# A change to a kernel

A Trainium2 kernel in raw Bass. Each change is traced through the code before it is run; then its result is given, and at the end why.

## The inputs

From the reference program:

~~~python
D_MODEL = 2048
BATCH = 1
SEQ = 256
DEPTH = 1
F32 = jnp.float32
MIX_WIDTH = D_MODEL
N_MIXERS = 4
GROUP_WIDTH = MIX_WIDTH // N_MIXERS
SWA_HEADS = 8
SWA_KV_HEADS = 2
SWA_HEAD_DIM = GROUP_WIDTH // SWA_HEADS
WINDOW = 128
SWA_BLOCK = 128
CONV_CH = GROUP_WIDTH
CONV_WIDTH = 31
MLA_HEADS = 4
MLA_Q_LORA = 512
MLA_KV_LORA = 256
MLA_NOPE = 128
MLA_ROPE = 64
MLA_V = GROUP_WIDTH // MLA_HEADS
MLA_QBLK = 128
ROPE_THETA = 10000.0
SSM_CH = GROUP_WIDTH
SSM_GROUP_IN = 16
SSM_GROUPS = SSM_CH // SSM_GROUP_IN
SSM_STATE = 64
DT_MIN = 0.001
DT_MAX = 0.1
REL_BUCKETS = 32
REL_MAX_DIST = 128
MEM_TOKENS = 256
XA_HEADS = 4
XA_HEAD_DIM = 128
N_EXPERT_GROUPS = 4
EXPERTS_PER_GROUP = 8
N_EXPERTS = N_EXPERT_GROUPS * EXPERTS_PER_GROUP
EXPERT_TOPK = 2
EXPERT_FF = 512
EXPERT_BLOCK = 256
NORM_EPS = 1e-6
NEG_INF = -1e30
IN_WIDTH = sum(IN_SPLITS)
kernel_name = 'hybrid_parallel_heads_hmoe_trunk'
~~~

The reference program's inputs, by name, type and shape:

~~~text
x: float32 [1, 256, 2048]
mem: float32 [1, 256, 2048]
rel_bias: float32 [32, 8]
ln_mix_g: float32 [1, 2048]
w_in: float32 [1, 2048, 3136]
swa_qn_g: float32 [1, 64]
swa_kn_g: float32 [1, 64]
swa_sinks: float32 [1, 8]
conv_dw_w: float32 [1, 31, 512]
conv_dw_b: float32 [1, 512]
conv_ln_g: float32 [1, 512]
conv_ln_b: float32 [1, 512]
conv_pw_w: float32 [1, 512, 512]
conv_pw_b: float32 [1, 512]
mla_qa_g: float32 [1, 512]
mla_kva_g: float32 [1, 256]
mla_wq_b: float32 [1, 512, 768]
mla_wkv_b: float32 [1, 256, 1024]
mla_qn_nope_g: float32 [1, 128]
mla_qn_rope_g: float32 [1, 64]
mla_kn_nope_g: float32 [1, 128]
mla_kn_rope_g: float32 [1, 64]
ssm_a_re: float32 [1, 32, 64]
ssm_a_im: float32 [1, 32, 64]
ssm_log_dt: float32 [1, 32]
ssm_b_re: float32 [1, 32, 64, 16]
ssm_b_im: float32 [1, 32, 64, 16]
ssm_c_re: float32 [1, 32, 16, 64]
ssm_c_im: float32 [1, 32, 16, 64]
ssm_d: float32 [1, 512]
ssm_glu_w: float32 [1, 512, 512]
ssm_glu_b: float32 [1, 512]
mix_out_g: float32 [1, 2048]
w_out: float32 [1, 2048, 2048]
ln_cross_g: float32 [1, 2048]
mem_ln_g: float32 [1, 2048]
xa_wq: float32 [1, 2048, 512]
xa_wk: float32 [1, 2048, 512]
xa_wv: float32 [1, 2048, 512]
xa_qn_g: float32 [1, 128]
xa_kn_g: float32 [1, 128]
xa_wo: float32 [1, 512, 2048]
ln_moe_g: float32 [1, 2048]
moe_w_group: float32 [1, 2048, 4]
moe_b_group: float32 [1, 4]
moe_w_expert: float32 [1, 2048, 32]
moe_b_expert: float32 [1, 32]
moe_w_gate: float32 [1, 32, 2048, 512]
moe_w_up: float32 [1, 32, 2048, 512]
moe_w_down: float32 [1, 32, 512, 2048]
~~~

## The kernel

This version passes the check below. Parts that the changes do not touch are left out, as marked.

~~~python
from contextlib import ExitStack
import numpy as np
import concourse.bass as bass
from concourse import mybir
F32 = mybir.dt.float32
F32R = mybir.dt.float32r
I32 = mybir.dt.int32
U32 = mybir.dt.uint32
ALU = mybir.AluOpType
ACT = mybir.ActivationFunctionType
AX = mybir.AxisListType
P = 128
T = 256
TT = T // P
D = 2048
# ... lines 16 to 100 left out
    for tt in range(TT):
        t += [f"cT{tt}{q}" for q in range(4)] + [f"xq{tt}"]
    for tt in range(TT):
        t += [f"qxT{tt}", f"xl{tt}0", f"xl{tt}1"]
    for tt in range(TT):
        t += [f"xp{tt}0", f"xp{tt}1", f"xo{tt}"] + [f"co{n}{tt}" for n in range(4)]
    for tt in range(TT):
# ... lines 108 to 126 left out
LAST_USE = {"u": "u1", "za": "za1", "zg": "zg1", "cq": "cq1", "ckv": "ckv1", "sq": "sq1", "skv": "skv1",
            "wqb": "mq11", "wkvb": "mkv11", "xv": "xv1", "glu": "glu1", "xk": "xk1", "pw": "pw1", "wo0": "wo01",
            "wo1": "wo11", "wo2": "wo21", "wo3": "wo31", "xq": "xq1"}
# ... lines 130 to 144 left out
SEMS = [
    "psum_filled", "psum_drained", "act_order", "dve_order", "pool_order",
    "const_in", "bias_in", "x_in0", "x_in1", "params_in", "ssm_in", "gain_in", "rows_in", "mem_in", "mem1_in",
    "mem_gain_in", "cross_gain_in", "moe_gain_in", "router_in", "dist_out", "band_in", "x2_out",
    "zeroed", "mean_sq", "xn", "step_size", "lam_in", "lam_out", "ssm_lam", "ssm_b", "ssm_c", "scan_done", "gate_th",
    "conv_done", "cq_n", "ckv_n", "mq_n", "mkv_n", "sq_n", "mem_sq", "mem_n", "gelu_in", "gelu_th", "gelu",
    "ml_max", "ml_exp", "ml_p", "sl_max", "sl_exp", "sl_p", "glu_o", "kx_n", "og_sq", "og_n", "conv_x", "conv_sq",
    "conv_y", "conv_th", "conv_z", "c_sq", "c_n", "qx_n", "xl_max", "xl_exp", "xl_p", "m_sq", "m_n", "g_max",
# ... lines 153 to 156 left out
def trunk(nc, inp, const_d, bucket_d, out):
    ctx = ExitStack()
    with ctx:
        def sb(name, shape, dt=F32, stack=ctx):
            return stack.enter_context(nc.sbuf_tensor(name, shape, dt))
# ... lines 162 to 173 left out
        X = sb("x_tok", [P, TT, D])
# ... lines 175 to 192 left out
        XN = sb("xn_tok", [P, D], stack=front)
# ... lines 194 to 213 left out
        L0, L1 = scr[:, 0:2048], scr[:, 7168:9216]
# ... lines 215 to 224 left out
        XNO = flat(OT[:, 0:8, :])
        xn_of = [XN[:, :], XNO]
# ... lines 227 to 252 left out
        RB = XN
# ... lines 254 to 260 left out
        GU = X[0:S2, 0, 0:1024]
        TH = X[:, 0, 1024:1024 + 4 * SLOTS]
        H2 = X[:, 0, 1280:1280 + 4 * SLOTS]
        YS = X[0:S2, 1, :]
# ... lines 265 to 267 left out
        def wait_task(eng, name):
            eng.wait_ge(s["psum_drained"], TASK_NO[name] + 1)
        def wait_filled(eng, name):
            eng.wait_ge(s["psum_filled"], TASK_NO[name] + 1)
        class Steps:
            def __init__(self, eng, order):
                self.eng, self.order, self.count = eng, order, {}
            def sent(self, ins, sem=None):
                sem = sem or self.order
                self.count[sem] = self.count.get(sem, 0) + 1
                ins.then_inc(s[sem], 1)
                return sem, self.count[sem]
            def link(self, ins, sem=None):
                sem, n = self.sent(ins, sem)
                self.eng.wait_ge(s[sem], n)
        def col(name, c=0):
            return PR[:, TAPS + ROW[name] + c:TAPS + ROW[name] + c + 1]
        in_w = inp["w_in"][0].rearrange("(p k) n -> p k n", k=KD)
        def piece_source(key):
            g, q = key
            if g in IN_COLS:
                a, n = IN_COLS[g]
                return in_w[:, 4 * q:4 * q + 4, a:a + n], 4, n
            if g in ("xv", "xk", "xq"):
                w = inp[{"xv": "xa_wv", "xk": "xa_wk", "xq": "xa_wq"}[g]][0]
                return w.rearrange("(p k) n -> p k n", k=KD)[:, 4 * q:4 * q + 4, :], 4, 512
            if g in ("glu", "pw"):
                w = inp[{"glu": "ssm_glu_w", "pw": "conv_pw_w"}[g]][0]
                return w.rearrange("(k p) n -> p k n", p=P), 4, 512
            if g == "wqb":
                w = inp["mla_wq_b"][0].rearrange("(p k) n -> p k n", k=4)
                return w[:, :, 384 * q:384 * q + 384], 4, 384
            if g == "wkvb":
                return inp["mla_wkv_b"][0].rearrange("(p k) n -> p k n", k=2), 2, 1024
            if g == "co":
                w = inp["xa_wo"][0].rearrange("(k p) n -> p k n", p=P)
                return w[:, :, 512 * q:512 * q + 512], 4, 512
            n = int(g[2:])
            w = inp["w_out"][0].rearrange("(k p) n -> p k n", p=P)
            return w[:, 4 * q:4 * q + 4, 512 * n:512 * n + 512], 4, 512
        def piece_view(key):
            _, k, n = piece_source(key)
            a = (PIECE_NO[key] % FRONT_RING) * PIECE
            return ring[:, a:a + k * n].rearrange("p (k n) -> p k n", k=k)
        def moe_source(e, q):
            if q < 8:
                w = inp["moe_w_gate" if q < 4 else "moe_w_up"][0].rearrange("e (p k) n -> p e k n", k=KD)
                return w[:, e, 4 * (q % 4):4 * (q % 4) + 4, :]
            w = inp["moe_w_down"][0].rearrange("e (p k) n -> p e k n", k=4)
            return w[:, e, :, 512 * (q - 8):512 * (q - 8) + 512]
        def moe_slot(q):
            a = MOE_SLOT[q] * PIECE
            return ring[:, a:a + PIECE]
        front_uses = [len([n for n in range(NP) if n % FRONT_RING == i]) if i < FRONT_RING else 0
                      for i in range(RING)]
        block = ctx.enter_context(nc.Block())
        @block.sync
        def _(sp):
            def sp_load(dst, src, sem):
                sp.dma_start(dst, src).then_inc(s[sem], 16)
            sp.dma_start(X[:, 0, :], inp["x"][0, 0:P, :]).then_inc(s["x_in0"], 16)
            sp.dma_start(GB[:, :], inp["ln_mix_g"].to_broadcast([P, D])).then_inc(s["gain_in"], 16)
            sp.dma_start(X[:, 1, :], inp["x"][0, P:T, :]).then_inc(s["x_in1"], 16)
            for i, key in enumerate(PIECES):
                if i >= FRONT_RING:
                    wait_filled(sp, LAST_USE[PIECES[i - FRONT_RING][0]])
                src, _, _ = piece_source(key)
                sp.dma_start(piece_view(key), src).then_inc(slot_in[i % FRONT_RING], 16)
                if key == ("u", 3):
                    for r, name in enumerate(("ssm_a_re", "ssm_a_im")):
                        sp_load(SR[:, r, :], inp[name][0].rearrange("(j g) n -> j (g n)", g=2), "ssm_in")
                    sp_load(SM[0:SSM_TILES, 0:2], inp["ssm_log_dt"][0].rearrange("(j g) -> j g", g=2), "ssm_in")
                    for c, name in enumerate(("ssm_b_re", "ssm_b_im")):
                        sp_load(b_raw[:, c, :].rearrange("p (j i) -> p j i", i=16),
                             inp[name][0].rearrange("(j g) n i -> (g n) j i", g=2), "ssm_in")
                    for c, name in enumerate(("ssm_c_re", "ssm_c_im")):
                        sp_load(c_raw[:, c, 0:256].rearrange("p (j n) -> p j n", j=4),
                             inp[name][0].rearrange("(j g) o n -> (g o) j n", g=8), "ssm_in")
                    sp.wait_ge(s["xn"], 2)
                    wait_filled(sp, "xT03")
# ... lines 348 to 360 stand in the diff
                if key == ("xq", 1):
                    wait_filled(sp, "wo31")
                    sp.dma_start(WR[:, :, 0:4], inp["moe_w_group"][0].rearrange("(p k) n -> p k n", k=KD)).then_inc(
                        s["router_in"], 16)
                    sp.dma_start(WR[:, :, 4:36], inp["moe_w_expert"][0].rearrange("(p k) n -> p k n", k=KD)).then_inc(
                        s["router_in"], 16)
            wait_filled(sp, "xo1")
            sp.dma_start(GB[:, :], inp["ln_moe_g"].to_broadcast([P, D])).then_inc(s["moe_gain_in"], 16)
            wait_filled(sp, "co31")
            for q in range(PPE):
                sp.dma_start(moe_slot(q).rearrange("p (k n) -> p k n", k=4), moe_source(0, q)).then_inc(
                    slot_in[MOE_SLOT[q]], 16)
                if q == 7:
                    wait_task(sp, "co31")
                    for tt in range(TT):
                        sp.dma_start(x2_d[P * tt:P * tt + P, :], X[:, tt, :]).then_inc(s["x2_out"], 16)
            sp.wait_ge(s["tables"], 1)
            n_reg = sp.value_load(n_blk[0:1, 0:1], min_val=2, max_val=MAX_BLOCKS)
            def load_pieces(block_no, j, qs):
                e = sp.value_load(blk_e[0:1, bass.ds(block_no, 1)], min_val=0, max_val=N_EXP - 1)
                for q in qs:
                    sp.wait_ge(s["lo_ready"], PPE * j + q + 1)
                    sp.dma_start(moe_slot(q).rearrange("p (e k n) -> p e k n", e=1, k=4),
                                 moe_source(bass.ds(e, 1), q)).then_inc(slot_in[MOE_SLOT[q]], 16)
            load_pieces(1, 1, range(8))
            with sp.Fori(2, n_reg) as j:
                load_pieces(j, j, range(8))
                load_pieces(j - 1, j, range(8, PPE))
            load_pieces(n_reg - 1, n_reg, range(8, PPE))
            sp.wait_ge(s["ring_free"], 1)
            sp.wait_ge(s["all_scattered"], 1)
            sp.wait_ge(s["x2_out"], 32)
            for i in range(4):
                tt, half = i // 2, i % 2
                src = rows_d.rearrange("(t p r) d -> t p r d", t=TT, r=4)[tt][:, :, 1024 * half:1024 * half + 1024]
                sp.dma_start(ring[:, 4096 * i:4096 * i + 4096].rearrange("p (r d) -> p r d", r=4), src).then_inc(
                    rows_back[i], 16)
                sp.dma_start(ring[:, 16384 + 1024 * i:16384 + 1024 * i + 1024],
                             x2_d[P * tt:P * tt + P, 1024 * half:1024 * half + 1024]).then_inc(rows_back[i], 16)
            for i in range(4):
                tt, half = i // 2, i % 2
                sp.wait_ge(s["summed"], i + 1)
                sp.dma_start(out[0, P * tt:P * tt + P, 1024 * half:1024 * half + 1024],
                             ring[:, 16384 + 1024 * i:16384 + 1024 * i + 1024]).then_inc(s["stored"], 16)
            sp.wait_ge(s["stored"], 64)
        @block.gpsimd
        def _(pool):
            st = Steps(pool, "pool_order")
            def load(dst, src, sem):
                pool.dma_start(dst, src).then_inc(s[sem], 16)
            load(VR[0:TAPS, 0:P], inp["conv_dw_w"][0].rearrange("w (k p) -> (w k) p", p=P), "params_in")
            for name, n in ROW_SIZE[:11]:
                load(VR[ROW[name]:ROW[name] + n, P:2 * P], inp[name][0].rearrange("(k p) -> k p", p=P), "params_in")
            for name in ("swa_qn_g", "swa_kn_g"):
                for i in range(2):
                    load(VR[ROW[name]:ROW[name] + 1, P + 64 * i:P + 64 * i + 64], inp[name], "params_in")
            load(VR[0:N_BUCKET, 256:264], inp["rel_bias"], "bias_in")
            load(VR[0:N_BUCKET + 1, 264:264 + BIAS_W], bucket_d, "bias_in")
            o = 0
            for name, n in (("swa_sinks", 8), ("mla_qn_rope_g", 64), ("mla_kn_rope_g", 64), ("moe_b_group", 4),
                            ("moe_b_expert", 32)):
                load(BC[:, o:o + n], inp[name].to_broadcast([P, n]), "rows_in")
                o += n
            load(GK[:, 0:4], inp["mla_qa_g"][0].rearrange("(p k) -> p k", k=4), "rows_in")
            load(GK[:, 4:6], inp["mla_kva_g"][0].rearrange("(p k) -> p k", k=2), "rows_in")
            wait_task(pool, "zg1")
            pool.wait_ge(s["zeroed"], 2)
            za = ZP[:, :, CONV_W - 1:]
            st.link(nc.gpsimd.tensor_scalar(ZG, ZG, 0.5, 0.5, ALU.mult, ALU.add))
            st.link(nc.gpsimd.tensor_tensor(za, za, ZG, ALU.mult))
            acc, product = OT[:, 4:8, :], ZG
            for w in range(CONV_W):
                tap = PR[:, GC * w:GC * w + GC].unsqueeze(2).to_broadcast([P, GC, T])
                st.link(nc.gpsimd.tensor_tensor(product if w else acc, ZP[:, :, w:w + T], tap, ALU.mult))
                if w:
                    st.link(nc.gpsimd.tensor_tensor(acc, acc, product, ALU.add))
            bias = PR[:, TAPS + ROW["conv_dw_b"]:TAPS + ROW["conv_dw_b"] + GC].unsqueeze(2).to_broadcast([P, GC, T])
            st.link(nc.gpsimd.tensor_tensor(acc, acc, bias, ALU.add), "conv_done")
            pool.wait_ge(s["tables"], 1)
            n_reg = pool.value_load(n_blk[0:1, 0:1], min_val=2, max_val=MAX_BLOCKS)
# ... lines 441 to 455 left out
        def _(pe):
# ... lines 457 to 518 left out
            for tt in range(TT):
                pe.wait_ge(s["xn"], tt + 1)
                model_transposes("xT", tt, xn_of[tt])
# ... lines 522 to 562 left out
            model_transposes("mT", 0, XN)
# ... lines 564 to 594 left out
            model_transposes("mT", 1, XN)
# ... lines 596 to 661 left out
            transposes("mp0", [L0[:, P * h:P * h + P] for h in range(4)])
# ... lines 663 to 665 left out
            for i in range(2):
                transposes(f"mp1{i}", [L0[:, 512 * (i + 1) + P * k:512 * (i + 1) + P * k + P] for k in range(4)])
# ... lines 668 to 693 left out
            for i in range(4):
                transposes(f"sp1{i}", [L0[:, 512 * i + P * k:512 * i + P * k + P] for k in range(4)])
# ... lines 696 to 704 left out
            for n in range(4):
                for tt in range(TT):
# ... lines 707 to 714 left out
                    filled(pe.matmul(b, ident, X[:, tt, 512 * n:512 * n + 512], start=False, stop=True))
            for tt in range(TT):
                pe.wait_ge(s["c_n"], tt + 1)
                model_transposes("cT", tt, xn_of[tt])
# ... lines 719 to 730 left out
            for n in range(TT):
# ... lines 732 to 742 left out
                for c in range(4):
# ... lines 744 to 748 left out
                    filled(pe.matmul(b, ident, X[:, n, 512 * c:512 * c + 512], start=False, stop=True))
            for tt in range(TT):
                pe.wait_ge(s["m_n"], tt + 1)
                model_transposes("hT", tt, xn_of[tt])
# ... lines 753 to 840 left out
        def _(act):
            st = Steps(act, "act_order")
            task = [0]
            act.dma_start(K[:, :], const_d).then_inc(s["const_in"], 16)
            def drain(name, dst, view=None, cols=512, parts=P, func=ACT.Copy, scale=1.0, bias=None):
# ... lines 846 to 850 left out
                if bias is None:
                    ins = nc.scalar.activation(dst, src, func, scale=scale)
                else:
                    ins = nc.scalar.activation(dst, src, func, bias=bias, scale=scale)
                ins.then_inc(s["psum_drained"], 1)
            def drain_parts(name, parts):
                assert TASKS[task[0]] == name, (name, TASKS[task[0]])
                act.wait_ge(s["psum_filled"], task[0] + 1)
                b = bank[task[0] % 8]
                task[0] += 1
                for i, (dst, src, kw) in enumerate(parts):
                    ins = nc.scalar.activation(dst, src(b), **kw)
                    if i < len(parts) - 1:
                        st.link(ins)
                    else:
                        ins.then_inc(s["psum_drained"], 1)
            def four(n):
                return lambda b: b.rearrange("p (k t) -> p k t", k=n)
            def mean_square(src, junk, at, sem):
                st.link(nc.scalar.activation(junk, src, ACT.Square, scale=float(D) ** -0.5,
                                             accum_out=SM[:, at:at + 1]), sem)
            def memory_square(i):
                for h in range(2):
                    st.link(nc.scalar.activation(flat(KNT[:, :, :]), XN[:, 1024 * h:1024 * h + 1024], ACT.Square,
                                                 scale=float(D) ** -0.5,
                                                 accum_out=SM[:, 272 + 2 * i + h:273 + 2 * i + h]),
                            "mem_sq" if h else None)
            def drain_model(prefix, tt):
                for q in range(4):
                    drain(f"{prefix}{tt}{q}", HT[:, 4 * q:4 * q + 4, P * tt:P * tt + P], four(4))
            def exps(scores, n, w, base, sem):
                for i in range(n):
                    ins = nc.scalar.activation(scores[:, w * i:w * i + w], scores[:, w * i:w * i + w], ACT.Exp,
                                               bias=SM[:, 224 + base + i:225 + base + i],
                                               accum_out=SM[:, 240 + base + i:241 + base + i])
                    st.link(ins, sem if i == n - 1 else None)
            act.wait_ge(s["x_in0"], 16)
            mean_square(X[:, 0, :], xn_of[0], 144, "mean_sq")
            act.wait_ge(s["x_in1"], 16)
            mean_square(X[:, 1, :], xn_of[1], 145, "mean_sq")
            drain_model("xT", 0)
            drain_model("xT", 1)
            act.wait_ge(s["ssm_in"], 16 * 7)
            st.link(nc.scalar.activation(SM[0:SSM_TILES, 2:4], SM[0:SSM_TILES, 0:2], ACT.Exp), "step_size")
            act.wait_ge(s["lam_in"], 1)
            st.link(nc.scalar.activation(SR[:, 4, :], SR[:, 2, :], ACT.Exp))
            st.link(nc.scalar.activation(SR[:, 6, :], SR[:, 3, :], ACT.Sin))
            st.link(nc.scalar.activation(SR[:, 7, :], SR[:, 3, :], ACT.Sin, scale=0.5), "lam_out")
            drain("u0", UT[:, 0:2, :], four(2))
            drain("u1", UT[:, 2:4, :], four(2))
            drain("ssmP", SM[:, 16:80], cols=64)
            drain("params", PR[:, :], cols=TAPS + NROW)
            drain("bias", DSB, cols=BIAS_W, parts=SWA_H)
            act.wait_ge(s["psum_drained"], TASK_NO["bias"] + 1)
            act.dma_start(dist_d, DSB).then_inc(s["dist_out"], 16)
            act.wait_ge(s["zeroed"], 1)
            drain("za0", ZP[:, 0:2, CONV_W - 1:CONV_W - 1 + T], four(2))
            for c in range(2):
                drain(f"ssmB{c}", BL[:, c, :, :], four(4))
            for c in range(2):
                drain(f"ssmC{c}", CL[:, c, :, :], four(4), scale=1.0 if c == 0 else -1.0)
            def drain_states(js):
                for j in js:
                    drain(f"bu{j}", XSt[:, :, j % HALF, :], four(2))
            drain_states(range(HALF))
            act.wait_ge(s["mem_in"], 16)
            memory_square(0)
            drain("za1", ZP[:, 2:4, CONV_W - 1:CONV_W - 1 + T], four(2))
            for i in range(2):
                drain(f"zg{i}", ZG[:, 2 * i:2 * i + 2, :], four(2), func=ACT.Tanh, scale=0.5)
            drain("cq0", CQ[:, 0, :])
            drain("y0", OT[:, 12:14, :], four(2))
            drain_states(range(HALF, SSM_TILES))
            drain("cq1", CQ[:, 1, :])
            for tt in range(TT):
                drain(f"ckv{tt}", CKV[:, tt, :], cols=320)
            act.wait_ge(s["psum_drained"], TASK_NO["bias"] + 1)
            for tt in range(TT):
                drain(f"sq{tt}", SQ[:, tt, :])
            act.wait_ge(s["dist_out"], 16)
            for tt in range(TT):
                drain(f"skv{tt}", SKV[:, tt, :], cols=256)
            drain("y1", OT[:, 14:16, :], four(2))
            drain_model("mT", 0)
            act.wait_ge(s["rows_in"], 16 * 7)
            for tt in range(TT):
                drain_parts(f"cqT{tt}", [(CQT[:, k, P * tt:P * tt + P], lambda b, k=k: b[:, P * k:P * k + P],
# ... lines 938 to 953 stand in the diff
                  lambda b: b.rearrange("p (t v q) -> p t v q", t=TT, v=SWA_KV), scale=col("swa_kn_g"))
            drain_model("mT", 1)
            drain("xv0", VX[:, 0, :])
            for tt in range(TT):
                drain(f"qnT{tt}", QNT[:, :, P * tt:P * tt + P], four(4), scale=col("mla_qn_nope_g"))
            for tt in range(TT):
                drain(f"qrT{tt}", QRT[0:64, :, P * tt:P * tt + P], four(4), parts=64)
            for tt in range(TT):
                drain(f"knT{tt}", KNT[:, :, P * tt:P * tt + P], four(4), scale=col("mla_kn_nope_g"))
            drain("krT", KRT[0:64, :], cols=T, parts=64)
            mla_scale = float(QK_D) ** -0.5
            drain("ml0", L0[:, 0:512], scale=mla_scale)
            drain("ml10", L0[:, 512:1024], scale=mla_scale)
            drain("ml11", L0[:, 1024:1536], scale=mla_scale)
            drain("sl00", L1[:, 0:512])
            drain("sl01", L1[:, 512:1024])
            act.wait_ge(s["ml_max"], 1)
            exps(L0[:, 0:512], 4, P, 0, "ml_exp")
            act.wait_ge(s["ml_max"], 2)
            exps(L0[:, 512:1536], 4, T, 4, "ml_exp")
            act.wait_ge(s["sink_in"], 1)
            st.link(nc.scalar.activation(SM[:, 256:264], SM[:, 256:264], ACT.Exp))
            exps(L1[:, 0:1024], 8, P, 0, "sl_exp")
            drain("xv1", VX[:, 1, :])
            drain("mp0", PT[:, 0:512])
            act.wait_ge(s["conv_done"], 1)
            drain("mo0", OT[:, 8:12, 0:P], four(4))
            drain("mp10", PT[:, 512:1024])
            drain("mp11", PT[:, 1024:1536])
            drain("mo1", OT[:, 8:12, P:T], four(4))
            for i in range(2):
                drain_parts(f"glu{i}", [(UT[:, 2 * i + f, :], lambda b, f=f: b[:, T * f:T * f + T],
                                         dict(func=ACT.Tanh, scale=0.5, bias=SM[:, 153 + 2 * i + f:154 + 2 * i + f]))
                                        for f in range(2)])
            drain("cm", RG[:, 0, :], cols=T, scale=1.0 / GW)
            for i in range(4):
                drain(f"sl1{i}", L0[:, 512 * i:512 * i + 512])
            act.wait_ge(s["sink_in"], 2)
            st.link(nc.scalar.activation(SM[:, 264:272], SM[:, 264:272], ACT.Exp))
            exps(L0[:, 0:2048], 8, T, 8, "sl_exp")
            drain("xk0", KX[:, 0, :])
            def root_mean_square(name, dst):
                drain(name, dst, cols=T, func=ACT.Sqrt, scale=1.0 / GW, bias=const("eps"))
            root_mean_square("cv", RG[:, 1, :])
            root_mean_square("gs2", RG2[:, 2, :])
            drain("sp00", PT[:, 0:512])
            drain("sp01", PT[:, 512:1024])
            drain("so0", OT[:, 0:4, 0:P], four(4))
            act.wait_ge(s["conv_y"], 1)
            st.link(nc.scalar.activation(SQG, ZT, ACT.Tanh, scale=0.5), "conv_th")
            drain("xk1", KX[:, 1, :])
            root_mean_square("gs3", RG2[:, 3, :])
            for i in range(2):
                drain_parts(f"pw{i}", [(OT[:, 4 + 2 * i + f, :], lambda b, f=f: b[:, T * f:T * f + T],
                                        dict(func=ACT.Identity, scale=1.0, bias=col("conv_pw_b", 2 * i + f)))
                                       for f in range(2)])
            for i in range(4):
                drain(f"sp1{i}", PT[:, 512 * i:512 * i + 512])
            drain("so1", OT[:, 0:4, P:T], four(4))
            for m in range(2):
                drain(f"kxT{m}", KXT[:, :, P * m:P * m + P], four(4), scale=col("xa_kn_g"))
            root_mean_square("gs1", RG2[:, 1, :])
            root_mean_square("gs0", RG2[:, 0, :])
# ... lines 1017 to 1027 stand in the diff
                for i in range(2):
                    drain(f"xl{n}{i}", XL[:, n, 2 * i:2 * i + 2, :], four(2), scale=float(P) ** -0.5)
            for n in range(TT):
                act.wait_ge(s["xl_max"], n + 1)
                exps(XL[:, n, :, :].rearrange("p h w -> p (h w)"), 4, T, 4 * n, "xl_exp")
            for n in range(TT):
                for i in range(2):
                    drain(f"xp{n}{i}", XPT[:, n, 4 * i:4 * i + 4, :], four(4))
                drain(f"xo{n}", XOT[:, :, P * n:P * n + P], four(4))
                if n:
                    wait_task(act, "co30")
                    mean_square(X[:, 0, :], xn_of[0], 150, "m_sq")
                for c in range(4):
                    drain(f"co{c}{n}", X[:, n, 512 * c:512 * c + 512])
            wait_task(act, "co31")
            mean_square(X[:, 1, :], xn_of[1], 151, "m_sq")
            for tt in range(TT):
                drain_model("hT", tt)
                drain(f"rl{tt}", RT[:, 128 + 36 * tt:164 + 36 * tt], cols=36)
            act.wait_ge(s["g_max"], 2)
            st.link(nc.scalar.activation(RB[:, 0:8], RB[:, 0:8], ACT.Exp))
            st.link(nc.scalar.activation(RB[:, 8:10], RB[:, 8:10], ACT.Exp), "g_exp")
            drain("pos", RT[:, 256:352], cols=96)
            drain("tab", RT[:, 480:480 + 2 * TABLE], cols=2 * TABLE)
            assert task[0] == len(TASKS)
            wait_task(act, "pos")
            act.wait_ge(s["split_h"], 4)
            act.wait_ge(s["x2_out"], 32)
            act.sem_inc(s["y_sb"], 5)
            def drain_rows(b, k0, n):
                act.wait_ge(s["gathered"], n)
                nc.scalar.activation(XG[:, k0:k0 + 8, :], b[:, :].rearrange("p (k m) -> p k m", k=8),
                                     ACT.Copy).then_inc(s["xg_ready"], 1)
            def high_part(j, at, q):
                seen = 16 * (front_uses[MOE_SLOT[q]] + (1 if q < 8 else 0))
                act.wait_ge(slot_in[MOE_SLOT[q]], 16 * j + seen)
                act.wait_ge(s["split_free"], PPE * j + at + 1)
                return nc.scalar.activation(WH[:, at % HI_RING, :], moe_slot(q), ACT.Copy)
            def drain_gate_up(j):
                act.wait_ge(s["split_free"], PPE * j + HI_RING + 8)
                for g in range(2):
                    nc.scalar.activation(GU[:, FF * g:FF * g + FF], gu[g][0:S2, :], ACT.Copy).then_inc(s["gu_sb"], 1)
            def tanh_gate(j):
                act.wait_ge(s["t_done"], j)
                nc.scalar.activation(TH, tb[:, 0:4 * SLOTS], ACT.Tanh, scale=0.5).then_inc(s["th_done"], 1)
            def drain_results(j, first, parts):
                act.wait_ge(s["dest_idx"], j)
                for n in parts:
                    act.wait_ge(s["split_free"], PPE * j + HI_RING + first + n + 1)
                    nc.scalar.activation(YS[:, 512 * n:512 * n + 512], yb[n % 2][0:S2, :], ACT.Copy,
                                         scale=dw[0:S2, 1:2]).then_inc(s["y_sb"], 1)
            for q in range(HI_RING):
                high_part(0, q, q).then_inc(s["hi_ready"], 1)
            for i in range(2):
                drain_rows(rest[i], 8 * i, i + 1)
            for q in range(HI_RING, 8):
                high_part(0, q, q).then_inc(s["hi_ready"], 1 if q < 7 else 5)
            drain_gate_up(0)
            drain_rows(rest[0], 0, 3)
            act.wait_ge(s["tables"], 1)
            n_reg = act.value_load(n_blk[0:1, 0:1], min_val=2, max_val=MAX_BLOCKS)
            def turn(j, last):
                drain_rows(rest[1], 8, 2 * j + 2)
                tanh_gate(j)
                for q in range(3, 11):
                    high_part(j, q, q).then_inc(s["hi_ready"], 1)
                drain_gate_up(j)
                high_part(j, 11, 11).then_inc(s["hi_ready"], 1)
                drain_results(j, 8, (0, 1))
                drain_rows(rest[0], 0, 2 * j + 3)
                if not last:
                    high_part(j + 1, 0, 0).then_inc(s["hi_ready"], 1)
                    high_part(j + 1, 1, 1).then_inc(s["hi_ready"], 1)
                drain_results(j, 8, (2, 3))
                if not last:
                    high_part(j + 1, 2, 2).then_inc(s["hi_ready"], 1)
            for q in range(3):
                high_part(1, q, q).then_inc(s["hi_ready"], 1)
            last_block = act.value_load(n_blk[0:1, 1:2], min_val=1, max_val=MAX_BLOCKS - 1)
            with act.Fori(1, last_block) as j:
# ... lines 1108 to 1114 left out
        def _(dve):
            st = Steps(dve, "dve_order")
            link = st.link
# ... lines 1118 to 1133 left out
            def head_norm(src, tmp, r, d, sem=None):
                t = tmp[:, 0:r * d].rearrange("p (r d) -> p r d", r=r)
                link(v.tensor_tensor(t, src, src, ALU.mult))
                link(v.tensor_reduce(SM[:, 160:160 + r], t, AX.X, ALU.add))
# ... lines 1138 to 1148 left out
            for tt in range(TT):
                dve.wait_ge(s["mean_sq"], tt + 1)
                model_norm(xn_of[tt], X[:, tt, :], GB[:, :], 144 + tt, "xn")
# ... lines 1152 to 1245 left out
            def memory_norm(i):
# ... lines 1247 to 1249 left out
                model_norm(XN[:, :], XN[:, :], GB[:, :], 146 + i, "mem_n")
# ... lines 1251 to 1285 left out
            link(v.tensor_reduce(SM[:, 160:164].rearrange("p (t v) -> p t v", t=TT), kt, AX.X, ALU.add))
# ... lines 1287 to 1297 left out
            g1 = L0[:, 0:1024].rearrange("p (k t) -> p k t", k=GC)
            link(v.tensor_tensor(g1, yo, yo, ALU.mult))
            link(v.tensor_scalar(g1, g1, 0.044715, 1.0, ALU.mult, ALU.add))
            link(v.tensor_tensor(g1, g1, yo, ALU.mult), "gelu_in")
            memory_norm(1)
            dve.wait_ge(s["gelu_th"], 1)
# ... lines 1304 to 1307 left out
            head_norm(q8[:, :, 0:NOPE], L0, TT * MLA_H, NOPE)
            qr = q8[:, :, NOPE:QK_D]
            head_norm(qr, L0, TT * MLA_H, ROPE)
            link(v.tensor_tensor(qr, qr, bc(BC[:, 8:72].unsqueeze(1), [P, TT * MLA_H, ROPE]), ALU.mult))
            link(rope(MQ.rearrange("p t (h n) -> p t h n", n=QK_D)[:, :, :, NOPE:QK_D], MLA_H, L0), "mq_n")
            wait_task(dve, "mkv11")
            head_norm(flat(MKV).rearrange("p (r n) -> p r n", n=256)[:, :, 0:NOPE], L0, TT * MLA_H, NOPE, "mkv_n")
            def row_maximum(scores, n, w, base, sem, sink=None):
                m, neg = SM[:, 208:208 + n], SM[:, 224 + base:224 + base + n]
                link(v.tensor_reduce(m, scores.rearrange("p (h w) -> p h w", w=w), AX.X, ALU.max))
# ... lines 1318 to 1327 left out
            for n, scores in ((0, L0[:, 0:512]), (1, L0[:, 512:1536])):
# ... lines 1329 to 1344 left out
            for n, scores in ((0, L0[:, 0:512]), (1, L0[:, 512:1536])):
# ... lines 1346 to 1369 left out
            window_maximum(1, L0[:, 0:2048])
# ... lines 1371 to 1381 left out
            window_normalise(1, L0[:, 0:2048])
            group_scale(3)
            wait_task(dve, "xk1")
            head_norm(flat(KX).rearrange("p (r n) -> p r n", n=P), XN, TT * XA_H, P, "kx_n")
# ... lines 1386 to 1392 left out
            for tt in range(TT):
                dve.wait_ge(s["c_sq"], tt + 1)
                model_norm(xn_of[tt], X[:, tt, :], GB2, 148 + tt, "c_n")
            wait_filled(dve, "cT03")
            for tt in range(TT):
                wait_task(dve, f"xq{tt}")
                head_norm(QX[:, tt, :].rearrange("p (r n) -> p r n", n=P), XN, XA_H, P, "qx_n")
# ... lines 1400 to 1406 left out
            for tt in range(TT):
                dve.wait_ge(s["m_sq"], tt + 1)
                model_norm(xn_of[tt], X[:, tt, :], GB[:, :], 150 + tt, "m_n")
                link(v.tensor_copy(HH[:, tt, :], xn_of[tt]), "split_h")
                link(v.tensor_tensor(HL[:, tt, :], xn_of[tt], HH[:, tt, :].bitcast(F32), ALU.subtract), "split_h")
# ... lines 1412 to 1427 left out
            def first_max(x, n, top, which, one_hot):
                t = take(TT, n)
                link(v.tensor_reduce(top, x, AX.X, ALU.max))
# ... lines 1431 to 1433 left out
                link(v.tensor_reduce(which, t, AX.X, ALU.min))
# ... lines 1435 to 1445 left out
            link(v.tensor_reduce(el, in_g.rearrange("p t g e -> p t e g"), AX.X, ALU.add))
# ... lines 1447 to 1465 left out
            link(v.tensor_reduce(gs, RB[:, 0:8].rearrange("p (t n) -> p t n", t=TT), AX.X, ALU.add))
# ... lines 1467 to 1498 left out
            link(v.tensor_reduce(be, started, AX.X, ALU.add))
            link(v.scalar_tensor_tensor(started, start, const("part"), start, ALU.is_le, ALU.mult))
            link(v.tensor_reduce(first, started, AX.X, ALU.max))
# ... lines 1502 to 1577 left out
_INS = ['x', 'mem', 'rel_bias', 'ln_mix_g', 'w_in', 'swa_qn_g', 'swa_kn_g', 'swa_sinks', 'conv_dw_w', 'conv_dw_b',
# ... lines 1579 to 1600 left out
~~~

## The check

Each version is built for the chip and then run in the instruction-level simulator with its race detector on. The run must end, and the outputs must be finite and agree with the reference within bounds. A version can fail by a data race, a semaphore race, a deadlock, NaN or inf, wrong values, a read of memory that it has not written, or a refusal by the build. The simulator fills memory that was never written with NaN and refuses most reads of bytes that still belong to an earlier tile.

## Change 1, to the kernel above

~~~diff
--- before.py
+++ after.py
@@ -348,13 +348,13 @@
                     sp.dma_start(XN[:, :], inp["mem"][0, 0:P, :]).then_inc(s["mem_in"], 16)
                     sp.dma_start(GB[:, :], inp["mem_ln_g"].to_broadcast([P, D])).then_inc(s["mem_gain_in"], 16)
                 if key == ("xv", 0):
+                    wait_filled(sp, "mT03")
+                    sp.dma_start(XN[:, :], inp["mem"][0, P:T, :]).then_inc(s["mem1_in"], 16)
                     sp.wait_ge(s["dist_out"], 16)
                     sp.wait_ge(s["sq_n"], 2)
                     for b in range(2):
                         band = bass.AP(dist_d.tensor, BIAS_W * b, [[1, P], [2 * BIAS_W, 4], [1, 2 * P]])
                         sp.dma_start(BT[:, 4 * b:4 * b + 4, :], band).then_inc(s["band_in"], 16)
-                    wait_filled(sp, "mT03")
-                    sp.dma_start(XN[:, :], inp["mem"][0, P:T, :]).then_inc(s["mem1_in"], 16)
                 if key == ("wo1", WO_ORDER[1]):
                     wait_filled(sp, "so1")
                     sp.dma_start(GB2, inp["ln_cross_g"].to_broadcast([P, D])).then_inc(s["cross_gain_in"], 16)
@@ -938,16 +938,16 @@
                                           dict(func=ACT.Copy, scale=GK[:, k:k + 1])) for k in range(4)])
             drain_parts("ckvT", [(CKVT[:, k, :], lambda b, k=k: b[:, T * k:T * k + T],
                                   dict(func=ACT.Copy, scale=GK[:, 4 + k:5 + k])) for k in range(2)])
+            act.wait_ge(s["mem1_in"], 16)
+            memory_square(1)
             for tt in range(TT):
                 for g in range(2):
                     drain(f"mq{tt}{g}", MQ[:, tt, 384 * g:384 * g + 384], cols=384)
+            act.wait_ge(s["gelu_in"], 1)
+            st.link(nc.scalar.activation(L0[:, 0:1024], L0[:, 0:1024], ACT.Tanh, scale=0.7978845608028654), "gelu_th")
             for tt in range(TT):
                 for g in range(2):
                     drain(f"mkv{tt}{g}", MKV[:, tt, 512 * g:512 * g + 512])
-            act.wait_ge(s["mem1_in"], 16)
-            memory_square(1)
-            act.wait_ge(s["gelu_in"], 1)
-            st.link(nc.scalar.activation(L0[:, 0:1024], L0[:, 0:1024], ACT.Tanh, scale=0.7978845608028654), "gelu_th")
             for tt in range(TT):
                 drain(f"sqT{tt}", SQT[:, :, P * tt:P * tt + P], four(4), scale=SM[:, 152:153])
             drain("skT", SKT[:, :, :].rearrange("p v (t q) -> p t v q", t=TT),
@@ -1017,11 +1017,14 @@
             for n in range(4):
                 for tt in range(TT):
                     drain(f"wo{n}{tt}", X[:, tt, 512 * n:512 * n + 512])
-                    if n == 3:
-                        wait_task(act, f"wo3{tt}")
-                        mean_square(X[:, tt, :], xn_of[tt], 148 + tt, "c_sq")
+                    if n == 3 and tt == 0:
+                        wait_task(act, "wo30")
+                        mean_square(X[:, 0, :], xn_of[0], 148, "c_sq")
             for tt in range(TT):
                 drain_model("cT", tt)
+                if tt == 0:
+                    wait_task(act, "wo31")
+                    mean_square(X[:, 1, :], xn_of[1], 149, "c_sq")
                 drain(f"xq{tt}", QX[:, tt, :])
             for n in range(TT):
                 drain(f"qxT{n}", QXT[:, :, P * n:P * n + P], four(4), scale=col("xa_qn_g"))
~~~

### Trace

1. The hunks.
   - Sync queue at key `("xv", 0)`: the wait on `mT03` and the load of `mem[0, P:T]` into `XN` (`mem1_in`) move ahead of the `dist_out` and `sq_n` waits and the two `BT` loads (`band_in`).
   - Scalar queue: the `mem1_in` wait and `memory_square(1)` (reads `XN`, writes `KNT` and `SM[:, 274:276]`) move ahead of the `mq` drains. The `gelu_in` wait and Tanh on `L0[:, 0:1024]` move between `mq` and `mkv`.
   - Scalar queue, cross-attention entry: `mean_square(X[:, 1, :], xn_of[1], 149, "c_sq")` moves from after `wo31` to after the four `cT0` drains.

2. Does the earlier load overwrite `XN` while memory rows 0 to 127 are in use? `memory_square(0)` precedes `memory_norm(0)`, which must precede `model_transposes("mT", 0, XN)`. `wait_filled(sp, "mT03")` still stands directly before the DMA and follows the last of four transposes. The Trainium skill (TensorE page) states that matmuls complete in program order, so all four reads have ended. That closes the write-after-read.

3. The load also loses its order after `sq_n` = 2. Does the vector engine use `XN` as scratch in the sq/skv norms? The printed uses of `XN` there are `memory_norm`; the later `head_norm(..., XN, ...)` calls are for `kx` and `qx`. The sq/skv norm lines are left out, so their temporary is not printed. No printed line shows an access. The `BT` loads keep both their waits.

4. Can the sync queue stall for ever at `mT03`? Both versions pass all three waits before the next piece is issued, so the set is unchanged. `drain_model("mT", 0)` lies before `cqT` on the scalar queue, so `mT03` needs none of the moved drains.

5. The scalar queue now stops at `act.wait_ge(s["mem1_in"], 16)` with `ckvT` drained and `mq00` not. Could a piece before `("xv", 0)` wait for `mq11` or `mkv11`? `PIECES` and `FRONT_RING` are left out. Those waits are on `psum_filled`, with `bank[task % 8]`: the drains shown run `mq00, mq01, mq10, mq11, mkv00, mkv01, mkv10, mkv11`, eight tasks. With everything through `ckvT` drained, eight banks are free for them, so even such a fill need not await a drain. No printed cycle arises.

6. `memory_square(1)` raises `mem_sq` from 1 to 2; its first half goes to `act_order`. Its `accum_out` columns are 274 and 275, apart from 272 and 273. `KNT` as junk is overwritten later on the same queue by `knT`, and each junk write is linked. Whether left-out vector lines use `KNT` is not shown.

7. Does `gelu_in` need an `mkv` drain, now behind it? The vector order is `g1` products, `"gelu_in"`, `memory_norm(1)`, `dve.wait_ge(s["gelu_th"], 1)`, the `MQ` norms with `mq_n`, then `wait_task(dve, "mkv11")`. The `mkv11` wait is after `gelu_th`. A possible `mq11` wait is met too, since all four `mq` drains precede the `gelu_in` wait. `memory_norm(1)` needs `mem_sq` = 2, already sent. No cycle.

8. The Tanh touches `L0` between `gelu_in` and `gelu_th`, when the vector engine is in `memory_norm(1)` on `XN`. The next printed use of `L0`, `head_norm(q8..., L0, ...)`, follows the `gelu_th` wait. `MKV` is normed with `L0` as scratch, so the two are evidently separate. The exclusion holds.

9. Third hunk, by hand: `wo30` drained, square of token tile 0, `c_sq` = 1; `wo31` drained. The vector engine norms tile 0, `c_n` = 1; the PE fills `cT00` to `cT03`; the scalar queue drains them, then `c_sq` = 2; the vector engine norms tile 1, `c_n` = 2; the PE may start `cT1`. The vector queue's `cT03` and `xq0` waits stand after both norms. `xq0` is drained after the square, and the task list puts `cT10` after `xq0`. Nothing in `cT0` needs `c_n` = 2.

10. Is `XNO`, that is `OT[:, 0:8, :]`, free? `wait_task(act, "wo31")` still precedes the write; `wo31` is the last output projection, so the PE reads of `OT` and the drain into `X[:, 1, :]` have completed. `cT0` reads `XN`, another buffer. `SM` column 149 is written once before the norm reads it. The operands and shapes are unchanged, hence legal.

11. The riskiest new access is the early `mem1` write of `XN`, closed by `wait_filled(sp, "mT03")`; what remains is an unprinted scratch formerly covered by `sq_n`. The printed lines show each moved wait fed by earlier work, so the forecast is a pass.

Verdict before the run: it passes the check (chance of passing: 85 in 100).

### Result

The version passed the check.

## Why change 1 passed

A near version failed with a data race:

~~~text
RaceCondition: Single-core race (core 0)
READ(x_tok) without proper synchronization with prior op WRITE(x_tok) which is Activation instruction #174, but this READ is only synchronized with Activation instructions through #173.
Prior Instruction I-3083 : ACT Activation wait:S[psum_filled]>=122 out=[dt.float32@x_tok_set+3584:[[4096, 128], [1, 512]]] in=[dt.float32@bank1_set:[[512, 128], [1, 512]], 0, 1, 0] func=ActivationFunctionType.Copy  update:S[psum_drained]++1
[cut]
~~~

From that version to this one:

~~~diff
--- before.py
+++ after.py
@@ -939,14 +939,14 @@
             drain_parts("ckvT", [(CKVT[:, k, :], lambda b, k=k: b[:, T * k:T * k + T],
                                   dict(func=ACT.Copy, scale=GK[:, 4 + k:5 + k])) for k in range(2)])
+            act.wait_ge(s["mem1_in"], 16)
+            memory_square(1)
             for tt in range(TT):
                 for g in range(2):
                     drain(f"mq{tt}{g}", MQ[:, tt, 384 * g:384 * g + 384], cols=384)
+            act.wait_ge(s["gelu_in"], 1)
+            st.link(nc.scalar.activation(L0[:, 0:1024], L0[:, 0:1024], ACT.Tanh, scale=0.7978845608028654), "gelu_th")
             for tt in range(TT):
                 for g in range(2):
                     drain(f"mkv{tt}{g}", MKV[:, tt, 512 * g:512 * g + 512])
-            act.wait_ge(s["mem1_in"], 16)
-            memory_square(1)
-            act.wait_ge(s["gelu_in"], 1)
-            st.link(nc.scalar.activation(L0[:, 0:1024], L0[:, 0:1024], ACT.Tanh, scale=0.7978845608028654), "gelu_th")
             for tt in range(TT):
                 drain(f"sqT{tt}", SQT[:, :, P * tt:P * tt + P], four(4), scale=SM[:, 152:153])
@@ -1024,4 +1024,5 @@
                 drain_model("cT", tt)
                 if tt == 0:
+                    wait_task(act, "wo31")
                     mean_square(X[:, 1, :], xn_of[1], 149, "c_sq")
                 drain(f"xq{tt}", QX[:, tt, :])
~~~

The weak place is the moved `mean_square(X[:, 1, :], xn_of[1], 149, "c_sq")`, which reads what `drain(f"wo{n}{tt}", X[:, tt, 512 * n:512 * n + 512])` writes. It holds because `wait_task(act, "wo31")` stands directly before it. `psum_drained` must then reach 122, which the `wo31` drain supplies on completion.

The near version lacks only that line in this place. Its message names the prior write: offset 3584 = 2048 + 1536, 512 elements wide, wait `psum_filled` >= 122. That is `X[:, 1, 1536:2048]`, the `wo31` drain. The reader is cut from the message; it is likely this `mean_square`. The earlier `wo30` wait covers drains up to `wo30` only. The four `cT0` drains in between do not help: with eight banks, their fills' bank waits need drains at most of tasks 114 to 117 (from 0), and their `c_n` wait only those through `wo30`, while `wo31` is task 121.

The deciding rule, from the message and this repair, is that queue order on the Activation engine does not order a read after an earlier write; a completion wait or an explicit drain must. The other differing hunk moves the memory square and Tanh and touches no `X`. Whether the near version would misread on a chip is not run; four Activation instructions separate the pair.

For the early memory load, `wait_filled(sp, "mT03")` still guards `XN`.

The trace in hindsight. The forecast was right. Step 10 decided it: it names `wait_task(act, "wo31")` and both things it covers, the PE reads of `OT` and the drain into `X[:, 1, :]`. No step's conclusion is proved false, but step 2 counts four transposes where `drain_model` shows four fills of four blocks each. Step 11, however, ranks the `mem1` write of `XN` as riskiest, while the near version broke at the `X` read. Steps 3, 5 and 6 rested on left-out lines (the sq/skv scratch, `PIECES`, vector uses of `KNT`). Step 7 allowed for an unprinted `mq11` wait, and step 8's "evidently separate" was a guess. The pass settles these doubts for the simulator only.

To carry over. When a Scalar-engine read of a freshly drained SBUF tile is moved behind other drains, check that the wait on the last drain's own completion count moves with it, since intervening instructions on that queue do not count as synchronization for the race detector.
